# A change to a kernel

A Trainium2 kernel in raw Bass. Each change is traced through the code before it is run; then its result is given, and at the end why.

## The inputs

From the reference program:

~~~python
D_MODEL = 1024
BATCH = 1
SEQ = 128
DEPTH = 2
DEC_BATCH = 1
DEC_SEQ = 128
PAST_LEN = 128
GRID_W = 64
N_MIXERS = 2
EPS = 1e-6
D_RNN = 1280
LRU_BLOCKS = 16
LRU_BLOCK = D_RNN // LRU_BLOCKS
CONV_W = 4
CONV_LEFT = 2
LRU_C = 8.0
N_HEADS = 8
HEAD_DIM = 64
V_DIM = 2 * HEAD_DIM
QK_W = N_HEADS * 2 * HEAD_DIM
ROPE_PAIRS = HEAD_DIM // 4
ROPE_THETA = 10000.0
Q_BLOCK = 128
N_EXPERTS = 64
N_GROUPS = 8
TOPK_GROUPS = 4
TOP_K = 8
D_EXPERT = 256
D_SHARED = 256
ROUTED_SCALE = 2.5
kernel_name = 'hybrid_rglru_diffattn_moe_diffusion_step'
_drawn_inputs = setup_inputs
def setup_inputs(seed: int = 0) -> dict:
    key = jax.random.key(seed)
    ks = jax.random.split(key, 32)
    n_lru = (DEPTH + N_MIXERS - 1) // N_MIXERS
    n_attn = DEPTH // N_MIXERS
    D = D_MODEL
    def nrm(k, shape, scale):
        return jax.random.normal(k, shape, jnp.float32) * scale
    u = jax.random.uniform(ks[15], (n_lru, 2, D_RNN), jnp.float32, 0.9, 0.999)
    return {
        'x_prompt': nrm(ks[0], (BATCH, SEQ, D), 1.0),
        'x_sample': nrm(ks[1], (DEC_BATCH, DEC_SEQ, D), 1.0),
        'c': nrm(ks[2], (DEC_BATCH, D), 1.0),
        'state_lru': nrm(ks[3], (DEC_BATCH, n_lru, 2, D_RNN), 0.5),
        'cache_k': nrm(ks[4], (DEC_BATCH, n_attn, PAST_LEN, N_HEADS, 2 * HEAD_DIM), 1.0),
        'cache_v': nrm(ks[5], (DEC_BATCH, n_attn, PAST_LEN, N_HEADS, V_DIM), 1.0),
        'c_ctx': nrm(ks[6], (D,), 1.0),
        'mod_w': nrm(ks[7], (DEPTH, D, 6 * D), 0.5 * D ** -0.5),
        'mod_b': nrm(ks[8], (DEPTH, 6 * D), 0.02),
        'norm_g': 1.0 + nrm(ks[9], (DEPTH, 4, D), 0.05),
        'lru_w_in': nrm(ks[10], (n_lru, D, 2 * D_RNN), D ** -0.5),
        'lru_conv_w': nrm(ks[11], (n_lru, CONV_W, D_RNN), CONV_W ** -0.5),
        'lru_conv_b': nrm(ks[12], (n_lru, D_RNN), 0.02),
        'lru_gate_w': nrm(ks[13], (n_lru, 2, 2, LRU_BLOCKS, LRU_BLOCK, LRU_BLOCK), LRU_BLOCK ** -0.5),
        'lru_gate_b': nrm(ks[14], (n_lru, 2, 2, D_RNN), 0.1),
        'lru_lambda': jnp.log(u) - jnp.log1p(-u),
        'lru_w_out': nrm(ks[16], (n_lru, D_RNN, D), D_RNN ** -0.5),
        'attn_w_qkv': nrm(ks[17], (n_attn, D, 3 * QK_W), D ** -0.5),
        'attn_lambda': nrm(ks[18], (n_attn, 4, HEAD_DIM), 0.1),
        'attn_subln': 1.0 + nrm(ks[19], (n_attn, V_DIM), 0.05),
        'attn_w_o': nrm(ks[20], (n_attn, N_HEADS * V_DIM, D), (N_HEADS * V_DIM) ** -0.5),
        'moe_router': nrm(ks[21], (DEPTH, D, N_EXPERTS), D ** -0.5),
        'moe_router_bias': nrm(ks[22], (DEPTH, N_EXPERTS), 0.01),
        'moe_w_gate': nrm(ks[23], (DEPTH, N_EXPERTS, D, D_EXPERT), D ** -0.5),
        'moe_w_up': nrm(ks[24], (DEPTH, N_EXPERTS, D, D_EXPERT), D ** -0.5),
        'moe_w_down': nrm(ks[25], (DEPTH, N_EXPERTS, D_EXPERT, D), D_EXPERT ** -0.5),
        'shared_w_gate': nrm(ks[26], (DEPTH, D, D_SHARED), D ** -0.5),
        'shared_w_up': nrm(ks[27], (DEPTH, D, D_SHARED), D ** -0.5),
        'shared_w_down': nrm(ks[28], (DEPTH, D_SHARED, D), D_SHARED ** -0.5),
    }
def setup_inputs(seed=0):
    import zlib
    import numpy as np
    out = dict(_drawn_inputs(seed))
    spreads = {}
    factors = {}
    for name, (base, spread) in spreads.items():
        noise = np.random.default_rng([zlib.crc32(name.encode()), seed]).standard_normal(out[name].shape)
        drawn = base * np.exp(spread * noise) if base else spread * noise
        out[name] = __import__('jax').numpy.asarray(drawn.astype(out[name].dtype))
    for name, factor in factors.items():
        out[name] = (out[name] * factor).astype(out[name].dtype)
    return out
~~~

## The kernel

This version passes the check below. Parts that the changes do not touch are left out, as marked.

~~~python
import math
from collections import namedtuple
from contextlib import ExitStack
import numpy as np
import concourse.bass as bass
from concourse import mybir
F32 = mybir.dt.float32
I32 = mybir.dt.int32
U32 = mybir.dt.uint32
BF16 = mybir.dt.bfloat16
ALU = mybir.AluOpType
ACT = mybir.ActivationFunctionType
AX = mybir.AxisListType.X
P = 128
NS = 2
T = NS * P
D = 1024
KD = D // P
R = 1280
# ... lines 20 to 23 left out
HD = 64
E = 64
NG = 8
TOPG = 4
# ... lines 28 to 33 stand in the diff
PASSES = 2 + ROUNDS * len(BODY)
COLS = 4 * PASSES
ITEMS = COLS + 2 * XITEMS
SUBS = {"A": (0, 0, 1, 1), "B": (0, 0, 1, 2), "D": (0, 0, 0, 1)}
FIRST = [sum(SUBS[q][-1] + 1 for q in BODY[:i]) for i in range(len(BODY))]
PER_ROUND = sum(SUBS[q][-1] + 1 for q in BODY)
def column_ranks():
    big, mid = iter(range(STATIC, STATIC + ROUNDS)), iter(range(STATIC + ROUNDS, E))
    lanes = [[(0, 2), (1, 2)], [(2, 2), (3, 2)]]
    n_mid = ROUNDS * (BODY.count("B") + 2 * BODY.count("A"))
    small = iter(range(STATIC + ROUNDS + n_mid, E))
    for _ in range(ROUNDS):
        for kind in BODY:
            if kind == "A":
                lanes.append([(next(mid), 2), (next(mid), 2)])
            elif kind == "B":
                lanes.append([(next(mid), 2), (next(small), 1), (next(small), 1)])
            else:
                lanes.append([(next(big), 3), (next(small), 1)])
    return [(rank, block) for places in lanes for rank, blocks in places for block in range(blocks)]
EPS = 1e-6
ROUTED = 2.5
# ... lines 56 to 62 stand in the diff
N_WIN = (4, 7, 10, 13)
N_GATE = 16
N_WOUT = (29, 32)
N_ROUTER = (30, 110)
N_EXPERT = (36, 112)
N_QKV, N_WO = 100, 106
N_LEFT_OUT = (0, 22, 23, 26, 27, 31, 33, 34, 35, 111)
EARLY, AHEAD = 3, 11
G_START = [0, 0, 128, 256, 384]
G_END = [256, 384, 512, 640, 640]
G_OFF = [0, 256, 640, 1024, 1408]
G_HALF = 1664
GATE_BANKS = (0, 1, 2, 3, 7)
# ... lines 76 to 81 left out
C_PLACE = C_RANK + COLS
C_KEY = C_PLACE + COLS
C_STEP = C_KEY + 1
C_N = C_STEP + 4
def constants():
# ... lines 87 to 96 left out
    for i, (rank, block) in enumerate(column_ranks()):
# ... lines 98 to 106 left out
    c[:, C_COS:C_COS + HD] = np.concatenate([np.cos(ar), np.cos(ar), np.cos(ac), np.cos(ac)], 1)
    c[:, C_SIN:C_SIN + HD] = np.concatenate([-np.sin(ar), np.sin(ar), -np.sin(ac), np.sin(ac)], 1)
    return c
# ... lines 110 to 116 stand in the diff
win_done gelu_ready xr_ready xc_ready gate_summed gates_ready tanh_exp_done q_ready m_ready
# ... lines 118 to 124 stand in the diff
oT_act oT_dve wo_done kv_stored outputs_stored y_done
""".split()
PAIR_SEMAPHORES = """
s_ready gathered xg_act xg_dve gu_done silu_ready h_ready h_turned hT_ready down_done
# ... lines 129 to 133 left out
class Steps:
    def __init__(self, eng, sem):
        self.eng, self.sem, self.n = eng, sem, 0
    def keep(self, ins):
        ins.then_inc(self.sem, 1)
        self.n += 1
# ... lines 140 to 146 stand in the diff
    y_prompt, y_sample, new_state, new_k, new_v = outs
    ctx = ExitStack()
    with ctx:
        def sb(name, shape, dt=F32):
            return ctx.enter_context(nc.sbuf_tensor(name, shape, dt))
        sem = {name: ctx.enter_context(nc.semaphore(name)) for name in SEMAPHORES}
        s = namedtuple("Signals", SEMAPHORES)(**sem)
        extra = [namedtuple("Extra", ["loaded"] + PAIR_SEMAPHORES)(
            *[sem[f"x{L}_{n}"] for n in ["loaded"] + PAIR_SEMAPHORES]) for L in (0, 1)]
        ring = sb("ring", [P, RING, SLOT])
        con = sb("con", [P, C_N])
        x = sb("x", [P, NS, D])
        hT = sb("hT", [P, KD, T])
        ggb = sb("ggb", [P, NS, D])
        diag = sb("diag", [P, 16, P])
        junk = sb("junk", [P, D])
        rows = sb("rows", [P, 4, P])
        vecs = sb("vecs", [P, 4, P])
        condT = sb("condT", [P, KD, 32])
        modT = sb("modT", [P, 2, 48, NS])
        amod = sb("amod", [P, 4, KD, NS])
        gg = sb("gg", [P, 4, KD, NS])
# ... lines 169 to 172 left out
        W = sb("W", [P, 15440])
        PS = ctx.enter_context(nc.psum_tensor("PS", [P, 8, 512], F32))
# ... lines 175 to 177 left out
        class Carve:
            def __init__(self):
                self.at = 0
            def __call__(self, *shape):
                n = math.prod(shape)
                v = W[:, self.at:self.at + n]
                self.at += n
                assert self.at <= 15440
# ... lines 186 to 195 left out
        mrow_early = W[:, c.at:c.at + EARLY * MB].rearrange("p (b h n) -> p b h n", b=EARLY, h=2)
        RA, IU, HF = c(KR, T), c(KR, T), c(KR, T)
        RAs = [RA, ring[:, 2, 2 * G_HALF:2 * G_HALF + KR * T].rearrange("p (c t) -> p c t", c=KR)]
        IUs = [IU, ring[:, 3, 2 * G_HALF:2 * G_HALF + KR * T].rearrange("p (c t) -> p c t", c=KR)]
        Qs = [[Q[:, k, :] for k in range(KR)],
              [hT[:, k, :] for k in range(KD)] + [junk[:, k * T:(k + 1) * T] for k in range(KR - KD)]]
# ... lines 202 to 206 left out
        x32 = W[:, NS * D:2 * NS * D]
        parts = [junk[:, :].bitcast(BF16), c(D).bitcast(BF16), c(D).bitcast(BF16)]
        xg, hE, hT2 = c(KD, P), c(F), c(2, P)
        c(D // 2)
        S = [c(P).bitcast(BF16).rearrange("p (s n) -> p s n", s=NS) for _ in range(2)]
# ... lines 212 to 214 left out
        com_rest = c(NS, COLS)
        shg, shh = c(2, T), c(2, T)
# ... lines 217 to 222 left out
        M, Mx, bM = c(COLS), c(XITEMS), c(XITEMS)
        key, above = c(E), c(E)
        xtab_place = c(COLS + XITEMS + 8)
        ppT, combT = c(T), c(T)
# ... lines 227 to 234 stand in the diff
        X_IDS, X_COUNT = COLS, COLS + XITEMS
        c = Carve()
        qkv = c(3, NS, D)
        kv_c = c(2, D)
        qT, kT = c(H, NS, P), c(H, 3, P)
        ot = qkv[:, 0]
        oT = hT
        rope = W[:, c.at:c.at + 2 * D].rearrange("p (w n) -> p w n", w=2)
# ... lines 243 to 246 left out
        ROW_SOURCES = [
            (0, 0, 64, a["norm_g"].rearrange("i j (k p) -> (i j k) p", p=P)),
            (0, 64, KD, as_rows(a["c_ctx"])), (0, 72, KD, as_rows(a["c"][0])),
# ... lines 250 to 273 left out
        for st, dst in ((0, 2), (None, 0), (1, 1)):
# ... lines 275 to 279 left out
        def slot(n):
            return ring[:, n % RING]
        def loaded(eng, n):
            eng.wait_ge(sem[f"slot{n % RING}_loaded"], slot_value(n))
# ... lines 284 to 301 left out
        def gvec(i, j):
            return vecs[:, 0, (i * 4 + j) * KD:(i * 4 + j + 1) * KD]
        def bc(ap, axis, n):
            v = ap.unsqueeze(axis)
            shape = list(v.shape)
            shape[axis] = n
            return v.to_broadcast(shape)
# ... lines 309 to 319 stand in the diff
                with eng.If(count > 2):
                    with eng.Fori(1, XITEMS // 2) as i:
                        with eng.If(i * 2 < count):
                            body(i)
        def by_rows(b):
            st, half = divmod(b, 2)
            return x32[:, st * D:(st + 1) * D].rearrange("p (k q) -> p k q", k=KD)[:, :, half * 64:(half + 1) * 64]
        def bank_rows(b):
            return PS[:, XM_BANKS[b], :].rearrange("p (q k) -> p k q", k=KD)
        block = ctx.enter_context(nc.Block())
        @block.sync
        def _(eng):
            def load_rows(n, src, k, width):
                v = ring_view(n, k, width)
                done = sem[f"slot{n % RING}_loaded"]
# ... lines 335 to 337 left out
                else:
                    cut = {8: (0, 3, 6, 8), 5: (0, 2, 4, 5)}[k]
                    pieces = [(slice(p, q), slice(0, width)) for p, q in zip(cut, cut[1:])]
                for rows_, cols in pieces:
                    eng.dma_start(v[:, rows_, cols], src[:, rows_, cols]).then_inc(done, 16)
            def load_gate_up(place, gate, up, done):
                v = place[:, 0:4096].rearrange("p (m n) -> p m n", m=2)
                for i, w in enumerate((gate, up)):
                    eng.dma_start(v[:, i, :], w.rearrange("(p k) f -> p (k f)", p=P)).then_inc(done, 16)
            def load_down(place, down, done):
                eng.dma_start(place[:, 4096:6144], down.rearrange("(p c) n -> p (c n)", p=P)).then_inc(done, 16)
            def load_shared(gate, up, down, done):
                v = shared_w[:, 0:4096].rearrange("p (k m f) -> p k m f", k=KD, m=2)
                for i, w in enumerate((gate, up)):
                    eng.dma_start(v[:, :, i, :], w.rearrange("(k p) f -> p k f", p=P)).then_inc(done, 16)
                eng.dma_start(shared_w[:, 4096:6144].rearrange("p (c n) -> p c n", c=2),
                              down.rearrange("(c p) n -> p c n", p=P)).then_inc(done, 16)
            def slot_sem(n):
                return sem[f"slot{n % RING}_loaded"]
            def moe_loads(L, free_router, free_shared, free_first):
                eng.wait_ge(*free_router)
                load_rows(N_ROUTER[L], a["moe_router"][L].rearrange("(k p) n -> p k n", p=P), KD, E)
                eng.wait_ge(*free_shared)
                load_shared(a["shared_w_gate"][L], a["shared_w_up"][L], a["shared_w_down"][L], s.shared_loaded)
                for e in (3, 1, 0, 2) if L == 0 else (3, 0, 1, 2):
# ... lines 363 to 369 stand in the diff
                        experts = [eng.value_load(xtab[0:1, bass.ds(it * 4 * len(BODY) + (2 * 4 + ID_COL[m]), 1)],
# ... lines 371 to 385 stand in the diff
                        eng.wait_ge(xs.down_done, i * 2)
                    for q in range(2):
                        e = eng.value_load(xtab[0:1, bass.ds(i * 2 + (X_IDS + q), 1)], min_val=0, max_val=E - 1)
                        load_gate_up(ring[:, q], a["moe_w_gate"][L, e], a["moe_w_up"][L, e], xs.loaded)
                        load_down(ring[:, q], a["moe_w_down"][L, e], xs.loaded)
                extra_pairs(eng, count, load_pair)
            def load_mod(m):
                L, j = divmod(m, 8)
                load_rows(N_MOD[m], a["mod_w"][L].rearrange("(k p) n -> p k n", p=P)
                          [:, :, j * MB:(j + 1) * MB], KD, MB)
            eng.wait_ge(s.consts_loaded, 16)
            eng.wait_ge(s.rows_loaded, 16 * ROW_LOADS)
            for n in range(1, N_GATE):
                if n > RING:
                    eng.wait_ge(*used(n - RING))
                if n in N_WIN:
                    j = N_WIN.index(n)
                    load_rows(n, a["lru_w_in"][0].rearrange("(k p) n -> p k n", p=P)
                              [:, :, j * HALF:(j + 1) * HALF], KD, HALF)
                else:
                    load_mod(N_MOD.index(n))
            for j in range(4):
                g, d = divmod(j, 2)
                eng.wait_ge(s.gate_zeroed, j + 1)
                store = ring[:, j, 0:2 * G_HALF].rearrange("p (h n) -> p h n", h=2)
                src = a["lru_gate_w"][0, d, g].rearrange("(h b) i j -> b i h j", h=2)
                for b in range(8):
                    r = b * BLK
                    while r < (b + 1) * BLK:
# ... lines 415 to 417 left out
                        eng.dma_start(store[r - k * P:end - k * P, :, col:col + BLK],
                                      src[b, r - b * BLK:end - b * BLK]).then_inc(sem[f"gate{j}_loaded"], 16)
# ... lines 420 to 426 left out
            for j in range(2):
                eng.wait_ge(s.mod_summed, 15 + j)
                load_rows(N_WOUT[j], a["lru_w_out"][0].rearrange("(k p) n -> p k n", p=P)
                          [:, 5 * j:5 * j + 5, :], 5, D)
# ... lines 431 to 433 left out
            for j in (2, 3, 0, 1, 4, 5):
                if j < 2:
                    eng.wait_ge(s.y_done, 1)
                elif j < 4:
                    eng.wait_ge(s.down_done, 2 * PASSES)
                else:
                    eng.wait_ge(s.qkv_summed, 2 * (j - 3))
                load_rows(N_QKV + j, a["attn_w_qkv"][0].rearrange("(k p) n -> p k n", p=P)
                          [:, :, j * 512:(j + 1) * 512], KD, 512)
            for j in range(4):
                eng.wait_ge(s.qkv_summed, 2 * (j + 3))
                load_rows(N_WO + j, a["attn_w_o"][0].rearrange("(k p) n -> p k n", p=P)
                          [:, 2 * j:2 * j + 2, :], 2, D)
# ... lines 447 to 457 left out
        def _(eng):
            for j in range(4):
                eng.wait_ge(*used(N_GATE + j - RING))
                eng.memset(ring[:, j, 0:2 * G_HALF], 0.0).then_inc(s.gate_zeroed, 1)
            for d in range(2):
                eng.wait_ge(s.gates_ready, KR * (d + 3))
                eng.wait_ge(s.xc_ready, KR)
# ... lines 465 to 470 stand in the diff
                eng.tensor_tensor(parts[2], x32, parts[1], ALU.subtract).then_inc(s.xm_pool, 1)
            eng.wait_ge(s.state_copied, 1)
# ... lines 473 to 480 left out
        def _(eng):
            def mm(out, lhsT, rhs, first, last):
                return eng.matmul(out, lhsT, rhs, start=first, stop=last, skip_group_check=True)
# ... lines 484 to 494 left out
            def sum_ggb(n, banks=(4, 5, 6, 7)):
                for b in range(4):
                    eng.wait_ge(s.diag_ready, 4 * n + b + 1)
                    if banks[b] in banks[:b]:
                        eng.wait_ge(s.ggb_ready, 4 * n + b - 1)
                    for i in range(4):
                        ins = mm(PS[:, banks[b], i * P:(i + 1) * P], ones, diag[:, 4 * b + i, :], i == 0, True)
                    ins.then_inc(s.ggb_summed, 1)
                eng.wait_ge(s.ggb_ready, 4 * (n + 1))
            eng.wait_ge(s.consts_loaded, 16)
            eng.wait_ge(s.rows_loaded, 16 * ROW_LOADS)
            for i, (n, at) in enumerate(ROW_TILES):
                ins = eng.transpose(PS[:, 7, at:at + n], rows[0:n, i, :], ident[0:n, 0:n])
            ins.then_inc(s.vecs_turned, 1)
            def sum_mod(m):
# ... lines 510 to 514 left out
                w = ring_view(N_MOD[m], KD, MB)
                for half in range(2):
                    for k in range(KD):
                        g = 32 * (k % 4)
                        ins = mm(PS[g:g + 32, mod_bank(m) + half, 0:MB // 2], condT[:, k, :],
                                 w[:, k, half * MB // 2:(half + 1) * MB // 2], k < 4, k >= 4)
                ins.then_inc(s.mod_summed, 1)
            def turn_mod(m):
                mod_copied(eng, m)
                for i in range(6):
                    at = 2 * (m * 6 + i)
                    ins = mm(PS[:, 6, at:at + 2], mod_rows(m)[:, i // 3, i % 3 * P:(i % 3 + 1) * P],
# ... lines 527 to 535 left out
            for c in range(2 * KR):
# ... lines 537 to 543 left out
                for k in range(KD):
                    ins = mm(PS[:, c % 4, 0:T], w[:, k, c % 5 * P:(c % 5 + 1) * P], hT[:, k, :],
                             k == 0, k == KD - 1)
# ... lines 547 to 554 left out
            for j in range(4):
                eng.wait_ge(sem[f"gate{j}_loaded"], 16 * GATE_DMAS)
                store = ring[:, j, 0:2 * G_HALF].rearrange("p (h n) -> p h n", h=2)
                for c in range(KR):
# ... lines 559 to 562 left out
                    for k in G_INPUTS[cc]:
                        at = G_OFF[k] + cc * P - G_START[k]
                        ins = mm(PS[:, GATE_BANKS[i % 5], 0:T], store[:, half, at:at + P], xc[:, half * 5 + k, :],
# ... lines 566 to 578 left out
            for c in range(KR):
                loaded(eng, N_WOUT[c // 5])
                eng.wait_ge(s.yT_ready, c + 1)
                w = ring_view(N_WOUT[c // 5], 5, D)
                for st in range(NS):
                    for half in range(2):
                        ins = mm(PS[:, 2 * st + half, :], gel[:, c, st * P:(st + 1) * P],
# ... lines 586 to 588 left out
                if c == 7:
                    sum_ggb(0, (4, 5, 4, 5))
# ... lines 591 to 595 left out
            def gather(sg_, j, Sb):
                eng.wait_ge(sg_.s_ready, j + 1)
                for half in range(2):
                    for i in range(4):
                        k = half * 4 + i
                        for part in range(3):
                            for st in range(NS):
                                ins = mm(PS[:, 6 + half, i * P:(i + 1) * P],
                                         parts[part][:, st * D + k * P:st * D + (k + 1) * P], Sb[:, st, :],
                                         part + st == 0, part + st == 3)
                    ins.then_inc(sg_.gathered, 1)
            def gate_up(sg_, j, places, wait_loaded):
                eng.wait_ge(sg_.xg_act, j + 1)
                eng.wait_ge(sg_.xg_dve, j + 1)
# ... lines 610 to 616 stand in the diff
            def turn_hidden(sg_, j):
                eng.wait_ge(sg_.h_ready, j + 1)
                for fc in range(2):
                    ins = eng.transpose(PS[:, 7, fc * P:(fc + 1) * P], hE[:, fc * P:(fc + 1) * P], ident)
                ins.then_inc(sg_.h_turned, 1)
            def down(sg_, j, places, wait_loaded):
                eng.wait_ge(sg_.hT_ready, j + 1)
                wait_loaded()
                for half in range(2):
                    for fc in range(2):
# ... lines 627 to 633 stand in the diff
                eng.wait_ge(sg_.xg_dve, j + 1)
                for st in range(NS):
                    mm(PS[:, 7, 256 + st * P:256 + (st + 1) * P], S[buf][:, st, :], ident16, st == 0, True)
                    ins = mm(PS[:, 7, 0:12], S[buf][:, st, :],
                             com3[:, st, bass.ds(item, 4), :].rearrange("p e q -> p (e q)"), False, st == 1)
                ins.then_inc(sg_.wT_turned, 1)
            def scatter(sg_, j, st, buf):
                eng.wait_ge(sg_.wT_ready, 5 * j + 1)
                for part in range(3):
                    eng.wait_ge((sg_.o_act, sg_.o_act, sg_.o_dve)[part], 3 * j + (2, 3, 3)[part])
                    for half in range(2):
                        ins = mm(PS[:, 2 * st + half, :], wT[buf][:, st * P:(st + 1) * P],
                                 oparts[part][:, half * 512:(half + 1) * 512], False, False)
                ins.then_inc(sg_.scattered, 1)
            def moe(L):
# ... lines 649 to 660 stand in the diff
                loaded(eng, N_ROUTER[L])
                w = ring_view(N_ROUTER[L], KD, E)
                for k in range(KD):
                    g = k % 2 * E
                    ins = mm(PS[g:g + E, 4, 0:T], w[:, k, :], hT[:, k, :], k < 2, k >= KD - 2)
                ins.then_inc(s.router_summed, 1)
                for b in range(4):
                    st, half = divmod(b, 2)
                    for i in range(4):
                        k = half * 4 + i
                        ins = eng.transpose(PS[:, XM_BANKS[b], i * P:(i + 1) * P],
                                            hT[:, k, st * P:(st + 1) * P], ident)
                    ins.then_inc(s.xm_turned, 1)
                eng.wait_ge(s.router_copied, L + 1)
                for st in range(NS):
                    ins = mm(PS[:, 7, st * E:(st + 1) * E], logitsT[:, st * P:(st + 1) * P],
# ... lines 677 to 679 left out
                w = shared_w[:, 0:4096].rearrange("p (k m f) -> p m k f", m=2, k=KD)
                for fc in range(2):
                    for m in range(2):
                        for k in range(KD):
                            ins = mm(PS[:, fc, m * T:(m + 1) * T], w[:, m, k, fc * P:(fc + 1) * P], hT[:, k, :],
                                     k == 0, k == KD - 1)
                    ins.then_inc(s.sh_summed, 1)
                    if fc == 0:
                        eng.wait_ge(s.router_copied, L + 1)
                        eng.wait_ge(s.xm_dve, 2 * L + 1)
                        eng.wait_ge(s.mask_ready, L + 1)
                        mm(PS[:, 4, 0:E], tri, mask[:, 0, :], True, True)
                        mm(PS[:, 4, E:2 * E], ones, mask[:, 0, :], True, False)
                        mm(PS[:, 4, E:2 * E], tri, mask[:, 1, :], False, True)
                        mm(PS[0:E, 5, 0:1], mask[:, 0, :], ones[:, 0:1], True, False)
                        mm(PS[0:E, 5, 0:1], mask[:, 1, :], ones[:, 0:1], False, True).then_inc(s.ranks_done, 1)
                eng.wait_ge(s.xm_act, 4 * (L + 1))
                eng.wait_ge(s.xm_pool, 2 * (L + 1))
                gather(s, L * PASSES, S[0])
                eng.wait_ge(s.plan_dve, PLAN_DVE["keys_ready"] + 4 * L)
                mm(PS[0:E, 5, 64:128], ones[0:E, 0:E], key[0:E, :], True, True).then_inc(s.plan_pe, 1)
                eng.wait_ge(s.pos_ready, L + 1)
# ... lines 702 to 704 left out
                ins.then_inc(s.ppT_turned, 1)
                turn_slots(s, 0, L * PASSES, 0)
                eng.wait_ge(s.plan_dve, PLAN_DVE["cols_ready"] + 4 * L)
                mm(PS[0:1, 5, 128:128 + COLS], ecol[0:E, :], M[0:E, :], True, True).then_inc(s.plan_pe, 1)
                pass_gate_up(L * PASSES, lanes("A", 0), [(0, 0), (1, 0)])
# ... lines 710 to 716 stand in the diff
                    mm(PS[:, 4, at:at + COLS], ppT[0:E, st * P:(st + 1) * P], M[0:E, :], True, True)
# ... lines 718 to 723 stand in the diff
                    at = 288 + st * 64
                    mm(PS[:, 5, at:at + 32], ppT[0:E, st * P:(st + 1) * P], Mx[0:E, :], True, False)
# ... lines 726 to 739 stand in the diff
                        for st in range(NS):
                            scatter(s, j - 1, st, (i + 1) % 2)
                    turn_hidden(s, j)
# ... lines 743 to 756 stand in the diff
                with eng.Fori(0, ROUNDS - 1) as it:
                    one_round(it, False)
                one_round(ROUNDS - 1, True)
                for st in range(NS):
                    scatter(s, (L + 1) * PASSES - 1, st, 1)
                xs = extra[L]
                count = eng.value_load(xtab[0:1, X_COUNT:X_COUNT + 1], min_val=0, max_val=XITEMS)
                def extra_pair(i):
                    gather(xs, i, S[0])
                    turn_slots(xs, i * 4 + COLS, i, 0)
                    gate_up(xs, i, lanes("A", 0), lambda: eng.wait_ge(xs.loaded, i * 96 + 96))
                    turn_hidden(xs, i)
                    down(xs, i, lanes("A", 0), lambda: None)
# ... lines 770 to 772 left out
                mm(PS[:, 7, 0:64], ident, ones[:, 0:64], True, True).then_inc(s.y_done, 1)
            moe(0)
            norm_in(2)
            for j in range(6):
                loaded(eng, N_QKV + j)
                w = ring_view(N_QKV + j, KD, 512)
                for st in range(NS):
                    if j >= 2:
                        eng.wait_ge((s.qkv_act, s.qkv_dve)[st], j - 1)
                    for k in range(KD):
                        ins = mm(PS[:, (2 * j + st) % 4, :], hT[:, k, st * P:(st + 1) * P], w[:, k, :],
                                 k == 0, k == KD - 1)
                    ins.then_inc(s.qkv_summed, 1)
            sum_ggb(2)
# ... lines 787 to 789 left out
            def turn_qk(first, end):
                for g in range(first, end):
# ... lines 792 to 802 left out
            for step in range(H + 3):
                if step < H:
# ... lines 805 to 808 left out
                    for hh in range(2):
                        h = 2 * (u % 4) + hh
                        for comp in range(2):
                            lo = comp * HD
                            keys = kT[lo:lo + HD, h, 2, :] if st == 0 else \
                                kT[lo:lo + HD, h, 0:2, :].rearrange("p a t -> p (a t)")
                            ins = mm(PS[:, 2 * (u % 2) + comp, hh * T:hh * T + P * (st + 1)],
                                     qT[lo:lo + HD, h, st, :], keys, True, True)
# ... lines 817 to 826 left out
                if step >= 3:
# ... lines 828 to 833 left out
                    for hh in range(2):
                        h = 2 * (u % 4) + hh
                        for kt, v in enumerate(vals):
                            at = (hh * len(vals) + kt) * P
# ... lines 838 to 861 left out
        def _(eng):
            act = Steps(eng, s.act_step)
            eng.dma_start(con[:, :], a["constants"]).then_inc(s.consts_loaded, 16)
            for tile_, at, n, src in ROW_SOURCES:
                eng.dma_start(rows[at:at + n, tile_, :], src).then_inc(s.rows_loaded, 16)
# ... lines 867 to 954 left out
            def silu(sg_, j):
                eng.wait_ge(sg_.gu_done, j + 1)
                eng.activation(sg, PS[:, 6, 0:F], ACT.Silu).then_inc(sg_.silu_ready, 1)
            def copy_hidden(sg_, j):
                eng.wait_ge(sg_.h_turned, j + 1)
# ... lines 960 to 963 left out
            def copy_down(sg_, j):
                for half in range(2):
                    eng.wait_ge(sg_.down_done, 2 * j + half + 1)
                    eng.copy(oparts[0][:, half * 512:(half + 1) * 512], PS[:, 4 + half, :]).then_inc(sg_.o_act, 1)
                eng.wait_ge(sg_.o_dve, 3 * j + 2)
                eng.copy(oparts[1], orest).then_inc(sg_.o_act, 1)
            def moe(L):
# ... lines 971 to 988 left out
                for fc in range(2):
                    eng.wait_ge(s.sh_summed, 2 * L + fc + 1)
                    eng.activation(shg[:, fc, :], PS[:, fc, 0:T], ACT.Silu).then_inc(s.sh_silu, 1)
                copy_gathered(s, L * PASSES)
# ... lines 993 to 1012 stand in the diff
                    silu(xs, i)
                    copy_hidden(xs, i)
# ... lines 1015 to 1073 left out
        def _(eng):
# ... lines 1075 to 1158 left out
            def adaln_vectors(first, end):
                lo, hi = 6 * first, 6 * end
# ... lines 1161 to 1208 left out
            for d in range(2):
                eng.wait_ge(s.ix_ready, d + 1)
                for c in range(KR):
# ... lines 1212 to 1215 left out
                    for st in range(NS):
                        cut = slice(st * P, (st + 1) * P)
# ... lines 1218 to 1243 left out
            def one_hots(sg_, item, j, buf):
                eng.tensor_tensor(S[buf].rearrange("p s (e n) -> p s e n", e=4),
                                  bc(bc(iota[:, 0:32], 1, 4), 1, NS),
                                  bc(posL[:, bass.ds(item, 4), :].rearrange("p e s -> p s e"), 3, 32),
                                  ALU.is_equal).then_inc(sg_.s_ready, 1)
# ... lines 1249 to 1254 left out
            def hidden(sg_, j):
                eng.wait_ge(sg_.silu_ready, j + 1)
                eng.wait_ge(sg_.wT_ready, 5 * j + 5)
                eng.scalar_tensor_tensor(out=hE.rearrange("p (c q) -> p c q", c=2),
                                         in0=sg.rearrange("p (q c) -> p c q", c=2), scalar=wslot[:, 0:1],
                                         in1=PS[:, 6, F:2 * F].rearrange("p (q c) -> p c q", c=2),
                                         op0=ALU.mult, op1=ALU.mult).then_inc(sg_.h_ready, 1)
# ... lines 1262 to 1278 left out
            def lowest_of_down(sg_, j):
                eng.wait_ge(sg_.o_act, 3 * j + 3)
                eng.tensor_tensor(oparts[2], orest, oparts[1], ALU.subtract).then_inc(sg_.o_dve, 1)
            def route(L):
# ... lines 1283 to 1320 left out
                eng.tensor_tensor(mask, rep, masked, ALU.is_lt).then_inc(s.mask_ready, 1)
                eng.wait_ge(s.mask_ready, L + 1)
# ... lines 1323 to 1330 left out
            def moe(L):
# ... lines 1332 to 1339 left out
                def shared_hidden(fc):
                    eng.wait_ge(s.sh_silu, 2 * L + fc + 1)
                    eng.tensor_tensor(shh[:, fc, :], shg[:, fc, :], PS[:, fc, T:2 * T], ALU.mult)\
                       .then_inc(s.sh_h, 1)
                def places(first, end, sub):
                    return posL[:, first + sub:end:2, :].rearrange("p e s -> p s e")
                def paired(first, end):
                    return lambda q: com3[:, :, first:end, q].rearrange("p s (e two) -> p s e two", two=2)
                eng.wait_ge(s.ranks_done, L + 1)
# ... lines 1349 to 1356 left out
                eng.tensor_scalar(key[0:E, :], ident[0:E, 0:E], nb[0:E, 0, 8:9], None, ALU.mult)\
                   .then_inc(s.plan_dve, 1)
                dve.settle()
                one_hots(s, 0, L * PASSES, 0)
                shared_hidden(0)
                weight_parts(paired(0, 2 * STATIC), bc(comb[:, :, 0:STATIC], 3, 2),
                             com_rest[:, :, 0:2 * STATIC].rearrange("p s (e two) -> p s e two", two=2))\
                    .then_inc(s.pos_ready, 1)
                copy_gathered(s, L * PASSES)
                eng.wait_ge(s.plan_pe, PLAN_PE["keys_spread"] + 5 * L)
                dve.keep(eng.tensor_scalar(above[0:E, :], PS[0:E, 5, 64:128], nb[0:E, 0, 8:9], None, ALU.is_gt))
                dve.settle()
                dve.keep(eng.tensor_reduce(nb[0:E, 0, 9:10], above[0:E, :], AX, ALU.add))
                dve.settle()
# ... lines 1371 to 1377 stand in the diff
                dve.keep(eng.tensor_scalar(nb[0:E, 0, 11:12], nb[0:E, 0, 10:11], -32.0, None, ALU.mult))
                dve.settle()
                dve.keep(eng.tensor_tensor(nb[0:E, 0, 7:8], PS[0:E, 5, 0:1], nb[0:E, 0, 11:12], ALU.add))
                dve.settle()
                dve.keep(eng.tensor_scalar(nb[0:E, 0, 0:4], con[0:E, C_STEP:C_STEP + 4], nb[0:E, 0, 7:8], None,
                                           ALU.is_lt))
# ... lines 1384 to 1391 stand in the diff
                dve.keep(eng.tensor_copy(xtab[0:1, X_COUNT:X_COUNT + 1], PS[0:1, 5, 16:17]))
                dve.settle()
                dve.keep(eng.tensor_tensor(nb[0:E, 0, 5:6], nb[0:E, 0, 6:7], nb[0:E, 0, 4:5], ALU.subtract))
# ... lines 1395 to 1403 left out
                eng.scalar_tensor_tensor(out=bM[0:E, :], in0=bM[0:E, :], scalar=nb[0:E, 0, 11:12], in1=Mx[0:E, :],
                                         op0=ALU.add, op1=ALU.mult).then_inc(s.plan_dve, 1)
                table = PS[:, 4, 0:4 * COLS].rearrange("p (s w e) -> p w s e", s=NS, w=2)
                eng.wait_ge(s.plan_pe, PLAN_PE["table_done"] + 5 * L)
                dve.keep(eng.tensor_tensor(posL[:, 2 * STATIC:COLS, :].rearrange("p e s -> p s e"),
                                           table[:, 0, :, 2 * STATIC:],
                                           bc(con[:, C_PLACE + 2 * STATIC:C_PLACE + COLS], 1, NS), ALU.add))
                dve.keep(weight_parts(lambda q: com3[:, :, 2 * STATIC:COLS, q], table[:, 1, :, 2 * STATIC:],
                                      com_rest[:, :, 2 * STATIC:COLS]))
                eng.wait_ge(s.plan_pe, PLAN_PE["extra_done"] + 5 * L)
                dve.keep(eng.tensor_copy(xtab[0:1, X_IDS:X_IDS + XITEMS], PS[0:1, 5, 256:288]))
                table = PS[:, 5, 288:416].rearrange("p (s w x) -> p w s x", s=NS, w=2)
                for sub in range(2):
                    dve.keep(eng.tensor_scalar(places(COLS, ITEMS, sub), table[:, 0], -1.0 - 32 * sub, None, ALU.add))
                dve.settle()
# ... lines 1419 to 1441 stand in the diff
                eng.wait_ge(s.scattered, 2 * (L + 1) * PASSES)
                count = eng.value_load(xtab[0:1, X_COUNT:X_COUNT + 1], min_val=0, max_val=XITEMS)
                def extra_pair(i):
                    one_hots(xs, i * 4 + COLS, i, 0)
                    copy_gathered(xs, i)
                    copy_slots(xs, i, 0)
                    hidden(xs, i)
# ... lines 1449 to 1551 left out
~~~

## The check

Each version is built for the chip and then run in the instruction-level simulator with its race detector on. The run must end, and the outputs must be finite and agree with the reference within bounds. A version can fail by a data race, a semaphore race, a deadlock, NaN or inf, wrong values, a read of memory that it has not written, or a refusal by the build. The simulator fills memory that was never written with NaN and refuses most reads of bytes that still belong to an earlier tile.

## Change 1, to the kernel above

~~~diff
--- before.py
+++ after.py
@@ -28,6 +28,9 @@
 F = 256
 SLOTS = 64
 XITEMS = T * 8 // SLOTS
+RING = 4
+WSLOTS = RING + 1
+LOADS = (E - RING) // WSLOTS + 1
 STATIC = 4
 BODY = "BABABABD"
 ROUNDS = 3
@@ -56,7 +59,6 @@
 BIG = 3.0e38
 LAM0 = 0.8 - 0.6 * math.exp(-0.3)
 SCALE = HD ** -0.5
-RING = 4
 SLOT = 6144
 MB = 768
 N_MOD = (1, 2, 3, 5, 6, 8, 9, 11, 12, 14, 15, 20, 21, 24, 25, 28)
@@ -110,7 +112,7 @@
 SEMAPHORES = """
 shared_loaded consts_loaded rows_loaded x_loaded vectors_loaded cache_loaded
 dve_first slot0_loaded slot1_loaded slot2_loaded slot3_loaded
-down0_loaded down1_loaded down2_loaded down3_loaded
+down0_loaded down1_loaded down2_loaded down3_loaded slot4_loaded down4_loaded
 gate0_loaded gate1_loaded gate2_loaded gate3_loaded gate_zeroed
 vecs_turned vecs_ready cond_ready mod_summed mod_act mod_dve mod_done mods_ready dve_step act_step
 rms_in xn_ready xT_turned hT_dve hT_act diag_ready ggb_summed ggb_ready
@@ -118,7 +120,7 @@
 ix_ready u_ready exps_done decay_ready yT_ready wout_half mixer_done
 state_ready state_turned state_copied state_stored rms_out x_new
 logits_done scores_ready xm_turned xm_dve xm_act xm_pool sh_summed sh_silu sh_h router_summed router_copied
-mask_ready ranks_done pos_ready plan_dve plan_pe ids_ready ppT_turned ppT_ready
+mask_ready ranks_done pos_ready plan_dve plan_pe ppT_turned ppT_ready
 xtable_ready
 lam_ready qkv_summed qkv_act qkv_dve roped qk_turned qkT_act qkT_dve
 sc_done nm_ready p_ready w_ready wt_turned wt_ready pv_done o_copied o_squared o_rms o_normed oT_turned
@@ -140,7 +142,7 @@
     def settle(self):
         self.eng.wait_ge(self.sem, self.n)
 def slot_value(n):
-    expert = [e for n0 in N_EXPERT for e in range(n0, n0 + E)]
+    expert = [e for n0 in N_EXPERT for e in range(n0, n0 + RING * LOADS)]
     silent = N_LEFT_OUT + tuple(range(N_GATE, N_GATE + RING))
     return sum(0 if m in silent else 32 if m in expert else 48 for m in range(n % RING, n + 1, RING))
 def trunk(nc, a, outs):
@@ -227,8 +229,10 @@
         sg = c(F)
         logitsT = sg
         shared_w = c(SLOT)
-        oparts = [shared_w[:, q * (D // 2):(q + 1) * (D // 2)].bitcast(BF16) for q in range(3)]
-        orest = shared_w[:, 3 * (D // 2):3 * (D // 2) + D]
+        hT_flat = hT[:, :, :].rearrange("p k t -> p (k t)")
+        orest = hT_flat[:, 0:D]
+        oparts = [hT_flat[:, D:D + D // 2].bitcast(BF16), hT_flat[:, D + D // 2:2 * D].bitcast(BF16),
+                  shg.rearrange("p c t -> p (c t)").bitcast(BF16)]
         ident16 = sb("ident16", [P, P // 2])[:, :].bitcast(BF16)
         idx = sb("idx", [P, NS, 8], U32)
         xtab = xtab_place.bitcast(I32)
@@ -309,11 +313,15 @@
         def ring_view(n, k, width):
             return slot(n)[:, 0:k * width].rearrange("p (k n) -> p k n", k=k)
         ID_COL = [4 * i + SUBS[kind].index(q) for i, kind in enumerate(BODY) for q in range(SUBS[kind][-1] + 1)]
-        FREED = [(0, 1), (2, 3)] + [[m + RING for m in range(FIRST[i], FIRST[i] + SUBS[kind][-1] + 1)
-                                     if m + RING < PER_ROUND] for i, kind in enumerate(BODY[:-1])]
+        FREED = [(1, 2, 0), (3, 4)] + [[m + WSLOTS for m in range(FIRST[i], FIRST[i] + SUBS[kind][-1] + 1)]
+                                       for i, kind in enumerate(BODY[:-2])]
+        def place(q):
+            return ring[:, q] if q < RING else shared_w
+        def turn(ms, it):
+            return [((RING + m) % WSLOTS, it * (PER_ROUND // WSLOTS) + (RING + m) // WSLOTS) for m in ms]
         def lanes(kind, first):
             cut = (0, 64, 128) if kind == "A" else (0, 32, 64, 96, 128)
-            return [(lo, hi - lo, (first + SUBS[kind][lo // 32]) % RING) for lo, hi in zip(cut, cut[1:])]
+            return [(lo, hi - lo, (first + SUBS[kind][lo // 32]) % WSLOTS) for lo, hi in zip(cut, cut[1:])]
         def extra_pairs(eng, count, body):
             with eng.If(count > 0):
                 body(0)
@@ -363,7 +371,7 @@
                     eng.wait_ge(*free_first[e])
                     load_gate_up(ring[:, e], a["moe_w_gate"][L, e], a["moe_w_up"][L, e], slot_sem(e))
                     load_down(ring[:, e], a["moe_w_down"][L, e], sem[f"down{e}_loaded"])
-                eng.wait_ge(s.ids_ready, L + 1)
+                eng.wait_ge(s.xtable_ready, 2 * L + 1)
                 with eng.Fori(0, ROUNDS) as it:
                     for p, taken in enumerate(FREED):
                         done = it * len(BODY) + (L * PASSES + p + 1)
@@ -371,15 +379,21 @@
                                                   min_val=0, max_val=E - 1) for m in taken]
                         eng.wait_ge(s.gu_done, done)
                         for m, e in zip(taken, experts):
-                            load_gate_up(ring[:, m % RING], a["moe_w_gate"][L, e], a["moe_w_up"][L, e],
-                                         slot_sem(m % RING))
+                            q = (RING + m) % WSLOTS
+                            if p == 0 and m == 0:
+                                eng.wait_ge(s.h_turned, L * PASSES + 1)
+                            load_gate_up(place(q), a["moe_w_gate"][L, e], a["moe_w_up"][L, e], sem[f"slot{q}_loaded"])
+                            if p == 0 and m == 0:
+                                load_down(place(q), a["moe_w_down"][L, e], sem[f"down{q}_loaded"])
                         eng.wait_ge(s.down_done, it * 2 * len(BODY) + 2 * (L * PASSES + p + 1))
                         for m, e in zip(taken, experts):
-                            load_down(ring[:, m % RING], a["moe_w_down"][L, e], sem[f"down{m % RING}_loaded"])
+                            q = (RING + m) % WSLOTS
+                            if not (p == 0 and m == 0):
+                                load_down(place(q), a["moe_w_down"][L, e], sem[f"down{q}_loaded"])
             def extra_loads(L):
                 xs = extra[L]
                 eng.wait_ge(s.down_done, 2 * (L + 1) * PASSES)
-                eng.wait_ge(s.xtable_ready, L + 1)
+                eng.wait_ge(s.xtable_ready, 2 * L + 2)
                 count = eng.value_load(xtab[0:1, X_COUNT:X_COUNT + 1], min_val=0, max_val=XITEMS)
                 def load_pair(i):
                     if not isinstance(i, int):
@@ -465,6 +479,7 @@
                 eng.tensor_tensor(IUs[d], IUs[d], xc, ALU.mult).then_inc(s.ix_ready, 1)
             def split(L):
                 eng.wait_ge(s.xm_act, 4 * L + 3)
+                eng.wait_ge(s.mask_ready, L + 1)
                 eng.tensor_tensor(x32, x32, parts[0], ALU.subtract).then_inc(s.xm_pool, 1)
                 eng.wait_ge(s.xm_act, 4 * L + 4)
                 eng.wait_ge(s.xm_pool, 2 * L + 1)
@@ -610,7 +625,7 @@
                 wait_loaded()
                 for k in range(KD):
                     for lo, n, q in places:
-                        w = ring[:, q, 0:4096].rearrange("p (m k f) -> p k m f", m=2, k=KD)
+                        w = place(q)[:, 0:4096].rearrange("p (m k f) -> p k m f", m=2, k=KD)
                         ins = mm(PS[lo:lo + n, 6, :].rearrange("p (m f) -> p m f", m=2),
                                  xg[:, k, lo:lo + n], w[:, k], k == 0, k == KD - 1)
                 ins.then_inc(sg_.gu_done, 1)
@@ -627,7 +642,7 @@
                         for lo, n, q in places:
                             at = 4096 + fc * D + half * 512
                             ins = mm(PS[lo:lo + n, 4 + half, :], hT2[:, fc, lo:lo + n],
-                                     ring[:, q, at:at + 512], fc == 0, fc == 1)
+                                     place(q)[:, at:at + 512], fc == 0, fc == 1)
                     ins.then_inc(sg_.down_done, 1)
             def turn_slots(sg_, item, j, buf):
                 eng.wait_ge(sg_.s_ready, j + 1)
@@ -649,12 +664,14 @@
                 def pass_gate_up(j, places, turn):
                     def wait_loaded():
                         for q, times in turn:
-                            eng.wait_ge(sem[f"slot{q}_loaded"], times * 32 + slot_value(N_EXPERT[L] + q))
+                            first_ = slot_value(N_EXPERT[L] + q) if q < RING else 32 * ((LOADS - 1) * L + 1)
+                            eng.wait_ge(sem[f"slot{q}_loaded"], times * 32 + first_)
                     gate_up(s, j, places, wait_loaded)
                 def pass_down(j, places, turn):
                     def wait_loaded():
                         for q, times in turn:
-                            eng.wait_ge(sem[f"down{q}_loaded"], times * 16 + (L * 256 + 16))
+                            first_ = 16 * ((LOADS if q < RING else LOADS - 1) * L + 1)
+                            eng.wait_ge(sem[f"down{q}_loaded"], times * 16 + first_)
                     down(s, j, places, wait_loaded)
                 n = 2 * L + 1
                 norm_in(n)
@@ -710,7 +727,6 @@
                 eng.wait_ge(s.plan_dve, PLAN_DVE["nb_ready"] + 4 * L)
                 mm(PS[0:E, 5, 8:9], tri[0:E, 0:E], nb[0:E, 0, 4:5], True, True)
                 mm(PS[0:1, 5, 16:17], nb[0:E, 0, 4:5], ones[0:E, 0:1], True, True).then_inc(s.plan_pe, 1)
-                sum_ggb(n, (2, 3, 2, 3))
                 eng.wait_ge(s.ppT_ready, L + 1)
                 for st in range(NS):
                     at = st * 2 * COLS
@@ -718,6 +734,14 @@
                     ins = mm(PS[:, 4, at + COLS:at + 2 * COLS], combT[0:E, st * P:(st + 1) * P],
                              M[0:E, :], True, True)
                 ins.then_inc(s.plan_pe, 1)
+                sum_ggb(n, (2, 3, 2, 3))
+                eng.wait_ge(s.sh_h, 2 * (L + 1))
+                w = shared_w[:, 4096:6144].rearrange("p (c n) -> p c n", c=2)
+                for st in range(NS):
+                    for half in range(2):
+                        for fc in range(2):
+                            ins = mm(PS[:, 2 * st + half, :], shh[:, fc, st * P:(st + 1) * P],
+                                     w[:, fc, half * 512:(half + 1) * 512], fc == 0, False)
                 eng.wait_ge(s.plan_dve, PLAN_DVE["m_cols_ready"] + 4 * L)
                 mm(PS[0:1, 5, 256:288], ecol[0:E, :], Mx[0:E, :], True, True)
                 for st in range(NS):
@@ -726,14 +750,6 @@
                     mm(PS[:, 5, at:at + 32], ones[0:E, :], bM[0:E, :], False, True)
                     ins = mm(PS[:, 5, at + 32:at + 64], combT[0:E, st * P:(st + 1) * P], Mx[0:E, :], True, True)
                 ins.then_inc(s.plan_pe, 1)
-                eng.wait_ge(s.sh_h, 2 * (L + 1))
-                w = shared_w[:, 4096:6144].rearrange("p (c n) -> p c n", c=2)
-                for st in range(NS):
-                    for half in range(2):
-                        for fc in range(2):
-                            ins = mm(PS[:, 2 * st + half, :], shh[:, fc, st * P:(st + 1) * P],
-                                     w[:, fc, half * 512:(half + 1) * 512], fc == 0, False)
-                eng.wait_ge(s.xtable_ready, L + 1)
                 def one_pass(j, i, places, turn, item, first=False, more=True):
                     if not first:
                         pass_gate_up(j, places, turn)
@@ -743,14 +759,15 @@
                     if more:
                         eng.wait_ge(s.hT_ready, j + 1)
                         gather(s, j + 1, S[(i + 1) % 2])
+                    if first:
+                        eng.wait_ge(s.xtable_ready, 2 * L + 2)
                     pass_down(j, places, turn)
                     if more:
                         turn_slots(s, item + 4, j + 1, (i + 1) % 2)
                 def one_round(it, last):
                     for i, kind in enumerate(BODY):
                         used_ = range(FIRST[i], FIRST[i] + SUBS[kind][-1] + 1)
-                        one_pass(it * len(BODY) + (L * PASSES + 2 + i), i, lanes(kind, FIRST[i]),
-                                 [(m % RING, it * (PER_ROUND // RING) + (1 + m // RING)) for m in used_],
+                        one_pass(it * len(BODY) + (L * PASSES + 2 + i), i, lanes(kind, RING + FIRST[i]), turn(used_, it),
                                  it * 4 * len(BODY) + 4 * (2 + i), more=not (last and i == len(BODY) - 1))
                 for i in range(2):
                     one_pass(L * PASSES + i, i, lanes("A", 2 * i), [(2 * i, 0), (2 * i + 1, 0)], 4 * i, first=i == 0)
@@ -993,20 +1010,23 @@
                 eng.wait_ge(s.ppT_turned, L + 1)
                 act.keep(eng.copy(ppT[0:E, :], PS[0:E, 4, 0:T]))
                 eng.copy(combT[0:E, :], PS[0:E, 4, T:2 * T]).then_inc(s.ppT_ready, 1)
+                silu(s, L * PASSES)
                 copy_ggb(n, (2, 3, 2, 3))
-                def group(it, last):
+                def group(it, last, first=False):
                     for i in range(2):
                         j = L * PASSES + it * 2 + i
-                        silu(s, j)
+                        if not (first and i == 0):
+                            silu(s, j)
                         copy_hidden(s, j)
                         if not (last and i == 1):
                             copy_gathered(s, j + 1)
                         copy_down(s, j)
-                with eng.Fori(0, PASSES // 2 - 1) as it:
+                group(0, False, True)
+                with eng.Fori(1, PASSES // 2 - 1) as it:
                     group(it, False)
                 group(PASSES // 2 - 1, True)
                 xs = extra[L]
-                eng.wait_ge(s.xtable_ready, L + 1)
+                eng.wait_ge(s.xtable_ready, 2 * L + 2)
                 count = eng.value_load(xtab[0:1, X_COUNT:X_COUNT + 1], min_val=0, max_val=XITEMS)
                 def extra_pair(i):
                     copy_gathered(xs, i)
@@ -1371,7 +1391,7 @@
                 eng.tensor_scalar(M[0:E, :], con[0:E, C_RANK:C_RANK + COLS], nb[0:E, 0, 9:10], None, ALU.is_equal)\
                    .then_inc(s.plan_dve, 1)
                 eng.wait_ge(s.plan_pe, PLAN_PE["ids_done"] + 5 * L)
-                eng.tensor_copy(xtab[0:1, 0:COLS], PS[0:1, 5, 128:128 + COLS]).then_inc(s.ids_ready, 1)
+                eng.tensor_copy(xtab[0:1, 0:COLS], PS[0:1, 5, 128:128 + COLS]).then_inc(s.xtable_ready, 1)
                 eng.wait_ge(s.plan_dve, PLAN_DVE["cols_ready"] + 4 * L)
                 dve.keep(eng.tensor_reduce(nb[0:E, 0, 10:11], M[0:E, :], AX, ALU.add))
                 dve.settle()
@@ -1384,8 +1404,10 @@
                 dve.settle()
                 eng.tensor_reduce(nb[0:E, 0, 4:5], nb[0:E, 0, 0:4], AX, ALU.add).then_inc(s.plan_dve, 1)
                 copy_slots(s, L * PASSES, 0)
+                shared_hidden(1)
+                one_hots(s, 4, L * PASSES + 1, 1)
                 diagonals(n)
-                shared_hidden(1)
+                hidden(s, L * PASSES)
                 eng.wait_ge(s.plan_pe, PLAN_PE["hi_done"] + 5 * L)
                 eng.wait_ge(s.plan_dve, PLAN_DVE["nb_ready"] + 4 * L)
                 dve.keep(eng.tensor_copy(nb[0:E, 0, 6:7], PS[0:E, 5, 8:9]))
@@ -1419,23 +1441,25 @@
                 weight_parts(paired(COLS, ITEMS), bc(table[:, 1], 3, 2),
                              com_rest[:, :, 0:2 * XITEMS].rearrange("p s (e two) -> p s e two", two=2))\
                     .then_inc(s.xtable_ready, 1)
-                eng.wait_ge(s.xtable_ready, L + 1)
+                eng.wait_ge(s.xtable_ready, 2 * L + 2)
                 eng.wait_ge(s.pos_ready, L + 1)
                 dve.settle()
-                def group(it, last):
+                def group(it, last, first=False):
                     for i in range(2):
                         j = L * PASSES + it * 2 + i
                         item = it * 8 + 4 * i
-                        if not (last and i == 1):
-                            one_hots(s, item + 4, j + 1, (i + 1) % 2)
-                        hidden(s, j)
+                        if not (first and i == 0):
+                            if not (last and i == 1):
+                                one_hots(s, item + 4, j + 1, (i + 1) % 2)
+                            hidden(s, j)
                         if not (last and i == 1):
                             copy_gathered(s, j + 1)
                         rest_of_down(s, j)
                         if not (last and i == 1):
                             copy_slots(s, j + 1, (i + 1) % 2)
                         lowest_of_down(s, j)
-                with eng.Fori(0, PASSES // 2 - 1) as it:
+                group(0, False, True)
+                with eng.Fori(1, PASSES // 2 - 1) as it:
                     group(it, False)
                 group(PASSES // 2 - 1, True)
                 xs = extra[L]
~~~

### Trace

1. Hunks in order.
   - Constants: `RING` moves up; `WSLOTS = 5` and `LOADS = 60 // 5 + 1 = 13` are new.
   - Semaphores: `slot4_loaded` and `down4_loaded` added, `ids_ready` removed.
   - `slot_value`: the expert range shrinks from 64 to `RING * LOADS` = 52.
   - `orest` and `oparts` move from `shared_w` to `hT` and `shg`.
   - `FREED`, `place`, `turn` and `lanes` go modulo 5; `shared_w` becomes slot 4.
   - Sync expert loop: order, slots, a special case for `p == 0 and m == 0`, waits on `xtable_ready` and `h_turned`.
   - Pool `split`: an added wait on `mask_ready`.
   - PE: `place(q)` in gate_up and down, new thresholds, `sum_ggb` and the shared down matmuls reordered, `xtable_ready` wait moved.
   - ACT and DVE: first silu, first hidden, `one_hots(s, 4, ...)` and `shared_hidden(1)` moved, first group peeled.

2. Numbers. The body's passes take 3,2,3,2,3,2,3,2 experts, so `PER_ROUND` = 20, `FIRST` = 0,3,5,8,10,13,15,18 and `PASSES` = 26. Three rounds give 60 experts, plus 4 static. Expert m sits in slot `(4 + m) % 5`. Per layer, slots 0 to 3 receive 1 + 12 = 13 loads and slot 4 receives 12.

3. Does `FREED` name every expert once? p=0 gives 1,2,0; p=1 gives 3,4; the next six give 5-7, 8-9, 10-12, 13-14, 15-17, 18-19. All 20 appear. In round 0, m=1 and m=2 go to slots 0 and 1, freed by pass 0, and m=3 and m=4 to slots 2 and 3, freed by pass 1. m=5 goes to slot 4, last used by body pass 0 (m=0), at p=2 with `done` = 3, which is that pass. Coverage holds.

4. PE thresholds. `turn([0], 0)` = (4, 0): waits for 32 on slot4 and 16 on down4, the first load. m=1 gives (0, 1), one load after the static one. In layer 1, slot 4 needs 32*(12+1) = 416 = 384 + 32. For down on q<4, 16*(13+1) = 224 = 208 + 16. These agree with step 2.

5. Slot 4, round 0. Can m=0 overwrite shared weights still being read? `eng.wait_ge(s.h_turned, L * PASSES + 1)` is met by `turn_hidden` of the layer's first pass. On PE that follows the shared gate/up and the shared down matmuls, and the Trainium skill (TensorE page) states that matmuls complete in program order. Both parts of `shared_w` are therefore free, and the early `load_down` is safe for `it` = 0, L = 0. Sync blocks nothing PE needs before that: the first pass uses static slots.

6. Slot 4, round 1. The condition `if p == 0 and m == 0:` does not mention `it`. With L=0, it=1, p=0: `done` = 8 + 1 = 9, and `eng.wait_ge(s.gu_done, done)` means passes 0 to 8 have finished gate/up. Pass 8 is body pass 6 of round 0 (j = 2 + 6), kind B, experts 15, 16, 17, in slots 19%5=4, 20%5=0, 21%5=1. Slot 4 therefore holds expert 15 while pass 8 runs.

7. Sync issues gate/up for m=1 (slot 0) and m=2 (slot 1), then for m=0 the wait `h_turned >= 1`, already met in round 0, then `load_gate_up(place(4))`, safe as gate/up of pass 8 is done. Next comes `load_down(place(q), ...)` writing `shared_w[:, 4096:6144]`. Only afterwards stands `eng.wait_ge(s.down_done, it * 2 * len(BODY) + 2 * (L * PASSES + p + 1))` = 18, the completion of pass 8's down.

8. Is pass 8's down ordered before that write by something else? PE after `gu_done` 9 does `turn_hidden`, `gather`, then `pass_down`, whose matmuls read `place(q)[:, at:at + 512]` with at from 4096, and q=4 among its lanes. The last `down_done` wait sync passed is it=0, p=7: 2*8 = 16, covering passes 0 to 7 only. `h_turned` 1 belongs to pass 0. Nothing else on sync waits on PE's later work. The other slots keep the guard through `if not (p == 0 and m == 0)`. So the DMA write of slot 4's down weights and the PE reads of the same bytes are unordered. Several megabytes queued ahead may delay the write in practice, but the DMA page of the Trainium skill offers the completion semaphore as the order and no elapsed time. The race repeats at it=2 with pass 16, whose body pass 6 again uses slot 4.

9. `slot_value` beyond layer 0. `expert` now covers 36..87 and 112..163. `N_QKV` stays 100 and `N_LEFT_OUT` stays `(0, 22, 23, 26, 27, 31, 33, 34, 35, 111)`. Numbers 88 to 99 are neither expert nor silent, so each counts 48. For n=100, m = 88, 92, 96 add 144 to the slot 0 threshold with no load behind them. `loaded(eng, N_QKV + 0)` on PE waits for 144 more than arrives. Loads j=0..3 reach each slot once; j=4, next on slot 0, waits `qkv_summed` 2, which PE would give only after passing. That is a certain deadlock after layer 0's MoE, if execution reaches it. The layer 0 waits use numbers up to 39 and are unaffected.

10. `orest`/`oparts` in `hT`: 1024 + 512 + 512 = 2048 floats = 8*256, and `shg` holds 512 floats = 1024 bf16. First writes follow `down_done` of pass 0, after all PE reads of `hT` for shared and router work. `shg` is last read by `shared_hidden(1)`, whose `sh_h` PE waits for before those downs. Closed.

11. `xtable_ready` counts 2L+1 for the ids and 2L+2 at the end, both from DVE in program order. Sync's first wait needs only ids, the later ones the rest. No other engine increments it in the printed lines. Closed.

12. Does the peeled first pass deadlock? ACT does `silu(s, 0)` after `ppT_ready`; PE gave `gu_done` before the table matmuls. DVE's `hidden` waits for silu and for `wT_ready` from `copy_slots`, then goes on to `hi_done`. PE's table matmuls wait for `ppT_ready` only, and `sum_ggb` finds `diagonals` issued before `hidden`. The `plan_pe` order is unchanged. `one_hots(s, 4, ...)` uses S[1], static places. No cycle found. The added Pool wait on `mask_ready` precedes the work feeding `gather`, and the route that gives the mask does not show a need of the split; its other lines are left out.

13. Weighing. Two faults stand. The unguarded `load_down` into slot 4 for `it` ≥ 1 (steps 6 to 8) occurs in layer 0's second round. The overcounted `slot_value` (step 9) hangs the later QKV stage. With a race detector on, the first one is met earlier. The forecast is a data race on the down weights in `shared_w[:, 4096:6144]`, with the QKV deadlock behind it should the detector not report the overlap.

Verdict before the run: it fails with a data race (chance of passing: 3 in 100).

### Result

The version failed with a data race.

~~~text
RaceCondition: Single-core race (core 0)
WRITE(W) without proper synchronization with prior op WRITE(W) that updates down4_loaded to 64, but this WRITE only waited on down4_loaded >= 48. Both are SDMA packets (numbered per (queue, engine) ring, over the whole run, in the order their producers registered them): prior is packets on HWDGE queue of SP (qSPDynamicHW) engines 0,1,2,3,4,5,6,7,8,9,10,11,12,13,14,15 (#183 on engine 0); current is packets on HWDGE queue of SP (qSPDynamicHW) engines 0,1,2,3,4,5,6,7,8,9,10,11,12,13,14,15 (#198 on engine 0): same ring (engine 0), but no packet from #183 up to (not including) #198 carries DMB or W [cut]
Prior Instruction I-666 :  SP DMACopy wait:S[down_done]>=R[SP_tmp_663] out=[dt.float32@W_set+13164:[[15440, 128], [1, 2048]], R64[SP_bcreg0_lo:SP_bcreg0_hi]] in=[dt.float32@in_moe_w_down_set:R[SP_tmp_647][[2048, 128], [1, 2048]], R64[SP_bcreg0_lo:SP_bcreg0_hi]] queue=qSPDynamicHW mode=Copy oob_is_err=True cce_op=AluOpType.bypass single_packet=False ant_dge_precooked=True  update:S[down4_loaded]+=16
Current Instruction I-293 :  SP DMACopy out=[dt.float32@W_set+13164:[[15440, 128], [1, 2048]], R64[SP_bcreg0_lo:SP_bcreg0_hi]] in=[dt.float32@in_moe_w_down_set:R[SP_tmp_289][[2048, 128], [1, 2048]], R64[SP_bcreg0_lo:SP_bcreg0_hi]] queue=qSPDynamicHW mode=Copy oob_is_err=True cce_op=AluOpType.bypass single_packet=False ant_dge_precooked=True  update:S[down4_loaded]+=16
~~~

## Trying a fix

Steps 6 to 8 found it: I-293 is the early `load_down` at `it` = 1, I-666 slot 4's fourth down load, raising `down4_loaded` to 64. A repair must put the existing `down_done` wait first. Step 9's silent numbers 88 to 99 are mended too.

~~~diff
--- before.py
+++ after.py
@@ -144,5 +144,5 @@
 def slot_value(n):
     expert = [e for n0 in N_EXPERT for e in range(n0, n0 + RING * LOADS)]
-    silent = N_LEFT_OUT + tuple(range(N_GATE, N_GATE + RING))
+    silent = N_LEFT_OUT + tuple(range(N_GATE, N_GATE + RING)) + tuple(range(N_EXPERT[0] + RING * LOADS, N_QKV))
     return sum(0 if m in silent else 32 if m in expert else 48 for m in range(n % RING, n + 1, RING))
 def trunk(nc, a, outs):
@@ -384,11 +384,8 @@
                                 eng.wait_ge(s.h_turned, L * PASSES + 1)
                             load_gate_up(place(q), a["moe_w_gate"][L, e], a["moe_w_up"][L, e], sem[f"slot{q}_loaded"])
-                            if p == 0 and m == 0:
-                                load_down(place(q), a["moe_w_down"][L, e], sem[f"down{q}_loaded"])
                         eng.wait_ge(s.down_done, it * 2 * len(BODY) + 2 * (L * PASSES + p + 1))
                         for m, e in zip(taken, experts):
                             q = (RING + m) % WSLOTS
-                            if not (p == 0 and m == 0):
-                                load_down(place(q), a["moe_w_down"][L, e], sem[f"down{q}_loaded"])
+                            load_down(place(q), a["moe_w_down"][L, e], sem[f"down{q}_loaded"])
             def extra_loads(L):
                 xs = extra[L]
~~~

At `it` = 1 the load now waits for `down_done` 18, so pass 8 has consumed the down weights whose arrival raised `down4_loaded` to 64. In round 0 it waits for pass 0, which uses static slots only, so no cycle arises. Making 88 to 99 silent removes 144 uncounted increments per slot before the QKV loads. What remains is a hidden fault in layer 1, where `shared_w` is reloaded under left-out waits. Chance of passing: 82 in 100.

The patched version passed the check.

The passing run confirms that the pair is ordered once every down load in that loop follows `down_done`; the patched version was not run on a chip. This cures the fault. It gives up the early load, and with it the overlap with pass 0's down in round 0, where `h_turned` sufficed: a wait that covers the slot's previous down, such as `down_done`, is needed only from `it` = 1 on, so the "must" above is too wide. The 144 called "uncounted" above are the reverse: `slot_value` counted them, and no load gave them. The `silent` hunk was not tested alone, so step 9's hang rests on the count in the printed code and was not seen in a run.

## Why change 1 failed

The deciding rule is on the Trainium skill's DMA page: two DMAs on one queue are not ordered in their writes, and what orders them is the first one's full completion count, waited for directly or through a signal from an engine that waited for it, as `down_done` is here. Before the change every down load in this loop followed the `down_done` wait for the slot's previous pass. A chip is exposed too: the bytes may mix, or pass 8 may multiply by the next expert's weights (not run).

The trace in hindsight. The verdict was right. Steps 6 to 8 decided it. Step 8 named the overlap with PE's reads in pass 8, while the message reports the neighbouring pair, the new write against expert 15's own load; one missing wait leaves both open.

Step 9's overcount stands in the failing version but was not reached, and the patched version removes it. Step 12's doubt about `mask_ready` rested on left-out lines; the patched version keeps that wait and passes.

To carry over. When a load in a loop is hoisted ahead of its guard for the first trip's sake, recompute for the later trips what the remaining waits prove, both for the buffer's last reader and for the previous DMA into it.
